# A change to a kernel

A Trainium2 kernel in Tile. Each change is traced through the code before it is run; then its result is given, and at the end why.

## The inputs

From the reference program:

~~~python
D_MODEL = 1024
BATCH = 1
SEQ = 1024
DEPTH = 2
DEC_BATCH = 8
DEC_SEQ = 8
PAST_LEN = 8192
PAGE_SIZE = 128
N_EVEN = (DEPTH + 1) // 2
N_ODD = DEPTH // 2
CONV_A_DIM = 512
CONV_A_WIDTH = 31
LN_EPS = 1e-5
RET_HEADS = 4
RET_QK_DIM = 128
RET_V_DIM = 128
RET_QK = RET_HEADS * RET_QK_DIM
RET_DIM = RET_HEADS * RET_V_DIM
RET_CHUNK = 128
ROPE_BASE = 10000.0
GN_EPS = 1e-5
IN_AB_DIM = 2 * CONV_A_DIM + 2 * RET_QK + 2 * RET_DIM
SPLIT_AB = (CONV_A_DIM, 2 * CONV_A_DIM, 2 * CONV_A_DIM + RET_QK, 2 * CONV_A_DIM + 2 * RET_QK, 2 * CONV_A_DIM + 2 * RET_QK + RET_DIM)
MIX_AB_DIM = CONV_A_DIM + RET_DIM
LRU_DIM = 1024
LRU_BLOCKS = 8
LRU_BLOCK = LRU_DIM // LRU_BLOCKS
LRU_CONV_WIDTH = 4
LRU_C = 8.0
FFN_DIM = 2816
FFN_CONV_WIDTH = 3
RMS_EPS = 1e-6
kernel_name = "hybrid_conformerconv_retention_rglru_convffn_step"
~~~

The reference program's inputs, by name, type and shape:

~~~text
x_prompt: float32 [1, 1024, 1024]
x_sample: float32 [8, 8, 1024]
state_conv_a: float32 [1, 8, 30, 512]
state_ret: float32 [1, 8, 4, 128, 128]
state_lru_conv: float32 [1, 8, 3, 1024]
state_lru_h: float32 [1, 8, 1024]
state_ffn_conv: float32 [2, 8, 2, 5632]
norm_mix: float32 [2, 1024]
norm_ffn: float32 [2, 1024]
norm_final: float32 [1024]
w_in_ab: float32 [1, 1024, 3072]
conv_a_w: float32 [1, 31, 512]
conv_a_b: float32 [1, 512]
ln_a_g: float32 [1, 512]
ln_a_b: float32 [1, 512]
gn_ret_g: float32 [1, 512]
w_out_ab: float32 [1, 1024, 1024]
w_in_c: float32 [1, 1024, 2048]
conv_c_w: float32 [1, 4, 1024]
conv_c_b: float32 [1, 1024]
w_lru_a: float32 [1, 8, 128, 128]
b_lru_a: float32 [1, 1024]
w_lru_x: float32 [1, 8, 128, 128]
b_lru_x: float32 [1, 1024]
lru_lambda: float32 [1, 1024]
w_out_c: float32 [1, 1024, 1024]
w_ffn_up: float32 [2, 1024, 5632]
ffn_conv_w: float32 [2, 3, 5632]
ffn_conv_b: float32 [2, 5632]
w_ffn_down: float32 [2, 2816, 1024]
~~~

## The kernel

This version passes the check below. Parts that the changes do not touch are left out, as marked.

~~~python
from contextlib import ExitStack
import concourse.bass as bass
import concourse.tile as tile
from concourse import mybir
from concourse._compat import with_exitstack
F32 = mybir.dt.float32
F32R = mybir.dt.float32r
AF = mybir.ActivationFunctionType
ALU = mybir.AluOpType
AX = mybir.AxisListType
P = 128
KD = 8
NP = 1024
NS = 64
NT = NP + NS
TT = [(0, 384), (384, 384), (768, 320)]
NFF = 22
EPS_RMS = 1e-6
EPS_LN = 1e-5
PAR = {}
_off = 0
for _name, _cols in (
    ("nmix0", 8), ("nffn0", 8), ("nmix1", 8), ("nffn1", 8), ("nfin", 8),
    ("ca_w", 31 * 4), ("ca_b", 4), ("ln_g", 4), ("ln_b", 4), ("gn_g", 4),
    ("cc_w", 4 * 8), ("cc_b", 8), ("ba", 8), ("bx", 8), ("lam", 8),
    ("fw0", 3 * 44), ("fb0", 44), ("fw1", 3 * 44), ("fb1", 44),
):
    PAR[_name] = _off
    _off += _cols
NPAR = _off
RC_TRI, RC_SM, RC_QD, RC_COL = 0, 128, 192, 192 + 512
NRC = RC_COL + 16
def weight_order():
# ... lines 34 to 36 left out
    for h in range(4):
        o += [("ab", 12 + h), ("ab", 16 + h), ("ab", 8 + h)]
        if h < 2:
            o += [("ab", 2 + h), ("ab", 6 + h)]
        else:
            o += [("ab", 20 + 2 * (h - 2)), ("ab", 21 + 2 * (h - 2))]
    o += [("oabB", 2), ("oabB", 3), ("oabA", 2), ("oabA", 3)] + [("oab", m) for m in range(4)]
    o += ffn_order(0)
    o += [("c", 8), ("c", 9), ("c", 0)]
    for i in range(1, 8):
        if i + 1 < 8:
            o.append(("c", 8 + i + 1))
        o.append(("c", i))
    o += [("oc", m) for m in range(8)]
    o += ffn_order(1)
    return o
def ffn_order(l):
    o = []
    for p in range(NFF):
        o += [("up%d" % l, p), ("up%d" % l, NFF + p)]
        if p % 2 == 0 and 2 <= p <= NFF - 4:
            o += [("dn%d" % l, p - 2), ("dn%d" % l, p - 1)]
    o += [("dn%d" % l, q) for q in range(NFF - 4, NFF)]
    return o
ORDER = weight_order()
@with_exitstack
def hybrid_step(ctx: ExitStack, tc: tile.TileContext, I, O):
    nc = tc.nc
    gammas = [1.0 - 2.0 ** (-5.0 - h) for h in range(4)]
    const = ctx.enter_context(tc.tile_pool(name="const", bufs=1))
    big = ctx.enter_context(tc.tile_pool(name="big", bufs=1))
    wpool = ctx.enter_context(tc.tile_pool(name="wpool", bufs=5))
    rawp = ctx.enter_context(tc.tile_pool(name="rawp", bufs=2))
    tmpp = ctx.enter_context(tc.tile_pool(name="tmpp", bufs=5))
    small = ctx.enter_context(tc.tile_pool(name="small", bufs=2))
    mmp = ctx.enter_context(tc.tile_pool(name="mmp", bufs=6, space=bass.MemoryType.PSUM))
    axp = ctx.enter_context(tc.tile_pool(name="axp", bufs=2, space=bass.MemoryType.PSUM))
    dramp = ctx.enter_context(tc.tile_pool(name="dramp", bufs=1, space=bass.MemoryType.DRAM))
    par = const.tile([P, NPAR], F32, name="par")
    ident = const.tile([P, P], F32, name="ident")
    epst = const.tile([P, 3], F32, name="epst")
    X = big.tile([P, KD, NT], F32, name="X")
    HH = big.tile([P, KD, NT], F32R, name="HH")
    HL = big.tile([P, KD, NT], F32R, name="HL")
    def pc(name, j):
        c = PAR[name] + j
        return par[:, c:c + 1]
    state = {"loaded": 0, "next": 0}
    wtiles = {}
    def load_to(n):
        while state["loaded"] < min(n, len(ORDER)):
            i = state["loaded"]
            raw = rawp.tile([P, 1024], F32, tag="raw", name="raw")
            nc.sync.dma_start(raw, I["w"][i])
            ws = wpool.tile([P, 2, KD, P], F32R, tag="ws", name="ws")
            whi = ws[:, 0].rearrange("p k f -> p (k f)")
            nc.scalar.activation(whi, raw, AF.Copy)
            nc.vector.tensor_tensor(ws[:, 1].rearrange("p k f -> p (k f)"), raw, whi.bitcast(F32), ALU.subtract)
            wtiles[i] = ws
            state["loaded"] += 1
    def get_w(key, ahead=4):
        i = state["next"]
        assert ORDER[i] == key, (ORDER[i], key)
        state["next"] += 1
        load_to(i + 1 + ahead)
        return wtiles.pop(i)
    def mm_tile(w, t):
        t0, n = TT[t]
        ps = mmp.tile([P, 512], F32, tag="mm", name="mm")
        last = KD - 1
        for k in range(KD):
            nc.tensor.matmul(ps[:, :n], w[:, 0, k], HH[:, k, t0:t0 + n], start=(k == 0), stop=False)
            nc.tensor.matmul(ps[:, :n], w[:, 0, k], HL[:, k, t0:t0 + n], start=False, stop=False)
            nc.tensor.matmul(ps[:, :n], w[:, 1, k], HH[:, k, t0:t0 + n], start=False, stop=(k == last))
        return ps
    def mm_group(ws, t):
        t0, n = TT[t]
        pss = [mmp.tile([P, 512], F32, tag="mm", name="mm") for _ in ws]
        for k in range(KD):
            for w, ps in zip(ws, pss):
                nc.tensor.matmul(ps[:, :n], w[:, 0, k], HH[:, k, t0:t0 + n], start=(k == 0), stop=False)
                nc.tensor.matmul(ps[:, :n], w[:, 1, k], HH[:, k, t0:t0 + n], start=False, stop=False)
                nc.tensor.matmul(ps[:, :n], w[:, 0, k], HL[:, k, t0:t0 + n], start=False, stop=(k == KD - 1))
        return pss
    def split(hi, lo, src):
        nc.scalar.activation(hi, src, AF.Copy)
        nc.vector.tensor_tensor(lo, src, hi.bitcast(F32), ALU.subtract)
    def rstd_bcast(acc, n, scale, eps_col):
        offs = [c * P for c in range(n // P)]
        if n % P:
            offs.append(n - P)
        nch = len(offs)
        pss = axp.tile([P, 512], F32, tag="ax", name="ax")
        for c, o in enumerate(offs):
            nc.tensor.transpose(pss[:, c * P:(c + 1) * P], acc[:, o:o + P], ident)
        r = small.tile([P, 4], F32, tag="r", name="r")
        nc.vector.tensor_reduce(r[:, :nch], pss[:, :nch * P].rearrange("p (c f) -> p c f", f=P), AX.X, ALU.add)
        nc.scalar.activation(r[:, :nch], r[:, :nch], AF.Sqrt, bias=epst[:, eps_col:eps_col + 1], scale=scale)
        nc.vector.reciprocal(r[:, :nch], r[:, :nch])
        psb = axp.tile([P, 512], F32, tag="ax", name="ax")
        for c, o in enumerate(offs):
            skip = 0 if c == 0 else max(0, offs[c - 1] + P - o)
            if skip:
                nc.tensor.transpose(psb[:, o + skip:o + P], r[skip:P, c:c + 1].to_broadcast([P - skip, P]),
                                    ident[skip:P, skip:P])
            else:
                nc.tensor.transpose(psb[:, o:o + P], r[:, c:c + 1].to_broadcast([P, P]), ident)
        return psb
    def rmsnorm(t, g, final=False):
        t0, n = TT[t]
        if final:
            step = 2 if t == 2 else 4
        acc = tmpp.tile([P, 512], F32, tag="tmp", name="acc")
        for m in range(KD):
            if m == 0:
                nc.scalar.activation(acc[:, :n], X[:, m, t0:t0 + n], AF.Square)
            else:
                sq = tmpp.tile([P, 512], F32, tag="tmp", name="sq")
                nc.scalar.activation(sq[:, :n], X[:, m, t0:t0 + n], AF.Square)
                nc.vector.tensor_tensor(acc[:, :n], acc[:, :n], sq[:, :n], ALU.add)
        psb = rstd_bcast(acc, n, 1.0 / 1024, 0)
        for m in range(KD):
            if final:
                nc.vector.scalar_tensor_tensor(X[:, m, t0:t0 + n], X[:, m, t0:t0 + n], pc(g, m), psb[:, :n],
                                               ALU.mult, ALU.mult)
                if m % step == step - 1:
                    nc.sync.dma_start(O["y"][:, m + 1 - step:m + 1, t0:t0 + n], X[:, m + 1 - step:m + 1, t0:t0 + n])
                continue
            hn = tmpp.tile([P, 512], F32, tag="tmp", name="hn")
            nc.vector.scalar_tensor_tensor(hn[:, :n], X[:, m, t0:t0 + n], pc(g, m), psb[:, :n], ALU.mult, ALU.mult)
            split(HH[:, m, t0:t0 + n], HL[:, m, t0:t0 + n], hn[:, :n])
    spill = [dramp.tile([P, KD, TT[t][1]], F32, name="spill%d" % t) for t in range(3)]
    def spill_x(t):
        t0, n = TT[t]
        nc.sync.dma_start(spill[t], X[:, :, t0:t0 + n])
    def unspill_x(t, m0=0, nm=4):
        t0, n = TT[t]
        nc.sync.dma_start(X[:, m0:m0 + nm, t0:t0 + n], spill[t][:, m0:m0 + nm])
    def out_proj(key, norm_g):
        NE = 3
        ws = []
        for m in range(NE):
            w = get_w((key, m))
            for t in range(3):
                t0, n = TT[t]
                ps = mm_tile(w, t)
                nc.vector.tensor_tensor(X[:, m, t0:t0 + n], X[:, m, t0:t0 + n], ps[:, :n], ALU.add)
        for m in range(NE, KD):
            ws.append(get_w((key, m), ahead=KD - 1 - m))
        for t in range(3):
            t0, n = TT[t]
            for m in range(NE, KD):
                ps = mm_tile(ws[m - NE], t)
                nc.vector.tensor_tensor(X[:, m, t0:t0 + n], X[:, m, t0:t0 + n], ps[:, :n], ALU.add)
            rmsnorm(t, norm_g)
    def half_mm(w, half, q, t):
        t0, n = TT[t]
        wv = w.rearrange("p e (k c) f -> p e k c f", c=2)
        for c in range(2):
            m = 2 * q + c
            ps = mmp.tile([P, 512], F32, tag="mm", name="mm")
            for k in range(4):
                kk = 4 * half + k
                nc.tensor.matmul(ps[:, :n], wv[:, 0, k, c], HH[:, kk, t0:t0 + n], start=(k == 0), stop=False)
                nc.tensor.matmul(ps[:, :n], wv[:, 1, k, c], HH[:, kk, t0:t0 + n], start=False, stop=False)
                nc.tensor.matmul(ps[:, :n], wv[:, 0, k, c], HL[:, kk, t0:t0 + n], start=False, stop=(k == 3))
            nc.vector.tensor_tensor(X[:, m, t0:t0 + n], X[:, m, t0:t0 + n], ps[:, :n], ALU.add)
    def ffn(l, norm_next, final):
        up, dn = "up%d" % l, "dn%d" % l
        fw, fb = "fw%d" % l, "fb%d" % l
        NE = 1026 + 80
        NY = NE - 2
        with ExitStack() as es:
            fp = es.enter_context(tc.tile_pool(name="ffn%d" % l, bufs=3))
            fst = fp.tile([P, 44, 18], F32, tag="fst", name="fst", bufs=1)
            nc.sync.dma_start(fst[:, :, 2:18], I["st_ffn"][l])
            def pair(p):
                tiles = (p, NFF + p)
                Z = []
                wts = []
                for f in tiles:
                    z = fp.tile([P, NE], F32, tag="Z", name="Z", bufs=3)
# ... lines 219 to 236 left out
            def act(tiles, Z):
                Y = []
                for j, f in enumerate(tiles):
                    z = Z[j]
                    y = fp.tile([P, NY], F32, tag="Y", name="Y", bufs=2)
# ... lines 242 to 251 left out
                a = fp.tile([P, 2, NT], F32R, tag="A", name="A", bufs=4)
# ... lines 253 to 260 left out
            def down(p0, acts, last):
                nq = len(acts)
                wd = [get_w((dn, p0 + q), ahead=4) for q in range(nq)]
                order = [(t, m) for t in range(3) for m in range(KD)] if last else \
                        [(t, m) for m in range(KD) for t in range(3)]
                for t, m in order:
                    t0, n = TT[t]
                    ps = mmp.tile([P, 512], F32, tag="mm", name="mm")
                    for q in range(nq):
                        a, w = acts[q], wd[q]
                        nc.tensor.matmul(ps[:, :n], w[:, 0, m], a[:, 0, t0:t0 + n], start=(q == 0), stop=False)
                        nc.tensor.matmul(ps[:, :n], w[:, 0, m], a[:, 1, t0:t0 + n], start=False, stop=False)
                        nc.tensor.matmul(ps[:, :n], w[:, 1, m], a[:, 0, t0:t0 + n], start=False, stop=(q == nq - 1))
                    nc.vector.tensor_tensor(X[:, m, t0:t0 + n], X[:, m, t0:t0 + n], ps[:, :n], ALU.add)
                    if last and m == KD - 1:
                        rmsnorm(t, norm_next, final)
                        if not final:
                            spill_x(t)
            pend = []
            for p in range(NFF):
                tz = pair(p)
                if p % 2 == 0 and 2 <= p <= NFF - 4:
                    down(p - 2, pend, False)
                    pend = []
                pend.append(act(*tz))
            nc.sync.dma_start(O["ffn"][l], fst)
            down(NFF - 4, pend, True)
    def bass_pad(y, NY):
        b = y[:, 1026:1026 + 78]
        full = b[:, 0:70].rearrange("p (b s) -> p b s", s=10)
        ap = full[:, :, 0:8]
        new = [list(x) for x in ap.ap]
        new[1][1] = 8
        return bass.AP(tensor=ap.tensor, offset=ap.offset, ap=new)
    def even_mixer():
        with ExitStack() as es:
            ep = es.enter_context(tc.tile_pool(name="even", bufs=1))
            cs = ep.tile([P, 2, NT], F32, name="cs")
            nc.sync.dma_start(cs, I["cs"])
            rc = ep.tile([P, NRC], F32, name="rc")
            nc.sync.dma_start(rc, I["rc"])
            Qm = ep.tile([P, 8, 64], F32, name="Qm")
            nc.gpsimd.memset(Qm, 0.0)
            M = X
            def glu(i0, tmajor):
                tiles = (i0,) if not tmajor else (0, 1)
                U, US, W = {}, {}, {}
                for i in tiles:
                    U[i] = ep.tile([P, 30 + NP], F32, tag="U", name="U", bufs=2)
                    US[i] = ep.tile([P, 8, 38], F32, tag="US", name="US", bufs=2)
                    nc.gpsimd.memset(U[i][:, 0:30], 0.0)
                    nc.sync.dma_start(US[i][:, :, 0:30], I["st_conv_a"][:, i])
                    W[i] = (get_w(("ab", i), ahead=4 if i > 1 else 3 - 2 * i), get_w(("ab", 4 + i), ahead=4 if i != 0 else 2))
                for t in range(3):
                    for i in tiles:
                        t0, n = TT[t]
                        psl = mm_tile(W[i][0], t)
                        psg = mm_tile(W[i][1], t)
                        sig = tmpp.tile([P, 512], F32, tag="tmp", name="sig")
                        nc.scalar.activation(sig[:, :n], psg[:, :n], AF.Sigmoid)
                        if t < 2:
                            nc.vector.tensor_tensor(U[i][:, 30 + t0:30 + t0 + n], sig[:, :n], psl[:, :n], ALU.mult)
                        else:
                            nc.vector.tensor_tensor(U[i][:, 30 + t0:30 + NP], sig[:, :256], psl[:, :256], ALU.mult)
                            nc.vector.tensor_tensor(US[i][:, :, 30:38],
                                                    sig[:, 256:320].rearrange("p (b s) -> p b s", s=8),
                                                    psl[:, 256:320].rearrange("p (b s) -> p b s", s=8), ALU.mult)
                for i in tiles:
                    nc.sync.dma_start(O["p_conv_a"][:, i], U[i][:, NP:NP + 30])
                    nc.sync.dma_start(O["s_conv_a"][:, i], US[i][:, :, 8:38])
                    pr = tc.cur_priority
                    tc.cur_priority = pr + 600
                    cv = M[:, i, 0:NP]
                    cvs = M[:, i, NP:NT].rearrange("p (b s) -> p b s", s=8)
                    for j in range(31):
                        wj = pc("ca_w", j * 4 + i)
                        if j == 0:
                            nc.vector.tensor_scalar(cv, U[i][:, 0:NP], wj, pc("ca_b", i), ALU.mult, ALU.add)
                            nc.vector.tensor_scalar(cvs, US[i][:, :, 0:8], wj, pc("ca_b", i), ALU.mult, ALU.add)
                        else:
                            nc.vector.scalar_tensor_tensor(cv, U[i][:, j:j + NP], wj, cv, ALU.mult, ALU.add)
                            nc.vector.scalar_tensor_tensor(cvs, US[i][:, :, j:j + 8], wj, cvs, ALU.mult, ALU.add)
                    tc.cur_priority = pr
            def rope(ps, t, dst):
                t0, n = TT[t]
                sw = tmpp.tile([P, 512], F32, tag="tmp", name="sw")
                nc.scalar.activation(sw[0:64, :n], ps[64:128, :n], AF.Copy)
                nc.scalar.activation(sw[64:128, :n], ps[0:64, :n], AF.Copy)
                nc.vector.tensor_tensor(dst, ps[:, :n], cs[:, 0, t0:t0 + n], ALU.mult)
                nc.vector.tensor_tensor(sw[:, :n], sw[:, :n], cs[:, 1, t0:t0 + n], ALU.mult)
                nc.vector.tensor_tensor(dst, dst, sw[:, :n], ALU.add)
            def head_proj(h):
                K = ep.tile([P, NT], F32, tag="K", name="K", bufs=1)
                V = ep.tile([P, NT], F32, tag="V", name="V", bufs=1)
                Q = M[:, 4 + h]
                S0 = ep.tile([P, 8, P], F32, tag="S0", name="S0", bufs=1)
                nc.sync.dma_start(S0, I["st_ret"][h])
                w = get_w(("ab", 12 + h))
                for t in range(3):
                    t0, n = TT[t]
                    rope(mm_tile(w, t), t, K[:, t0:t0 + n])
                w = get_w(("ab", 16 + h))
                for t in range(3):
                    t0, n = TT[t]
                    nc.scalar.activation(V[:, t0:t0 + n], mm_tile(w, t)[:, :n], AF.Copy)
                w = get_w(("ab", 8 + h))
                for t in range(3):
                    t0, n = TT[t]
                    rope(mm_tile(w, t), t, Q[:, t0:t0 + n])
                qd = rc[:, RC_QD + h * P:RC_QD + (h + 1) * P]
                Qp = Q[:, 0:NP].rearrange("p (c i) -> p c i", i=P)
                nc.vector.tensor_tensor(Qp, Qp, qd[:, None, :].to_broadcast([P, 8, P]), ALU.mult)
                Qs = Q[:, NP:NT].rearrange("p (b s) -> p b s", s=8)
                nc.vector.tensor_tensor(Qs, Qs, qd[:, None, 0:8].to_broadcast([P, 8, 8]), ALU.mult)
                return Q, K, V, S0
            def aux():
                return axp.tile([P, 512], F32, tag="ax", name="ax")
            def retention(h, Q, K, V, S0):
                col = lambda j: rc[:, RC_COL + 4 * h + j:RC_COL + 4 * h + j + 1]
                vtm = ep.tile([P, 9, P], F32, tag="vtm", name="vtm")
                ktm = ep.tile([P, 9, P], F32, tag="ktm", name="ktm")
                scm = ep.tile([P, 9, P], F32, tag="scm", name="scm")
                S = ep.tile([P, 8, P], F32, tag="S", name="S")
                nm = small.tile([P, 9], F32, tag="nm", name="nm")
                ss = small.tile([P, 9], F32, tag="ss", name="ss")
                def center(po, c0, n, rows):
                    nmv = nm[:rows, c0:c0 + n]
                    nc.vector.tensor_reduce(nmv, po[:rows, :n * P].rearrange("p (c v) -> p c v", v=P), AX.X, ALU.add)
                    nc.vector.tensor_scalar(nmv, nmv, -1.0 / 128, None, ALU.mult)
                    for q in range(n):
                        c = c0 + q
                        nc.scalar.activation(scm[:rows, c], po[:rows, q * P:(q + 1) * P], AF.Identity,
                                             bias=nm[:rows, c:c + 1])
                        junk = tmpp.tile([P, 512], F32, tag="tmp", name="junk")
                        nc.scalar.activation(junk[:rows, :P], scm[:rows, c], AF.Square, accum_out=ss[:rows, c:c + 1])
# ... lines 396 to 455 left out
                vbd = ep.tile([64, 8, P], F32, tag="V", name="vbd", bufs=1)
# ... lines 457 to 466 left out
                rg = small.tile([P, 9], F32, tag="rg", name="rg")
# ... lines 468 to 480 left out
                nc.tensor.transpose(pt[:, 0:64], scm[:64, 8], ident[:64, :64])
                nc.scalar.activation(Q[:, NP:NT], pt[:, 0:64], AF.Copy, scale=pc("gn_g", h))
            def gate(h):
                w = get_w(("ab", 20 + h))
                for t in range(3):
                    t0, n = TT[t]
                    ps = mm_tile(w, t)
                    sg = ep.tile([P, 384], F32, tag="sg", name="sg", bufs=2)
                    nc.scalar.activation(sg[:, :n], ps[:, :n], AF.Silu)
                    nc.vector.tensor_tensor(M[:, 4 + h, t0:t0 + n], M[:, 4 + h, t0:t0 + n], sg[:, :n], ALU.mult)
            def layernorm(t):
                t0, n = TT[t]
                chunks = [(o, min(P, n - o)) for o in range(0, n, P)]
                nm = small.tile([P, 3], F32, tag="lnm", name="lnm")
                ss = small.tile([P, 3], F32, tag="lss", name="lss")
                xt = []
                for c, (o, w) in enumerate(chunks):
                    pt = aux()
                    for i in range(4):
                        nc.tensor.transpose(pt[:w, i * P:(i + 1) * P], M[:, i, t0 + o:t0 + o + w], ident)
                    x = tmpp.tile([P, 512], F32, tag="tmp", name="xt")
                    nc.scalar.activation(x[:w], pt[:w], AF.Copy, accum_out=nm[:w, c:c + 1])
                    nc.vector.tensor_scalar(nm[:w, c:c + 1], nm[:w, c:c + 1], -1.0 / 512, None, ALU.mult)
                    junk = tmpp.tile([P, 512], F32, tag="tmp", name="junk")
                    nc.scalar.activation(junk[:w], pt[:w], AF.Square, bias=nm[:w, c:c + 1], accum_out=ss[:w, c:c + 1])
                    xt.append(x)
                nf = n // P
                nc.scalar.activation(ss[:, :nf], ss[:, :nf], AF.Sqrt, bias=epst[:, 1:2], scale=1.0 / 512)
                if n % P:
                    nc.scalar.activation(ss[:64, nf:nf + 1], ss[:64, nf:nf + 1], AF.Sqrt, bias=epst[:64, 1:2],
                                         scale=1.0 / 512)
                for c, (o, w) in enumerate(chunks):
                    nc.vector.reciprocal(ss[:w, c:c + 1], ss[:w, c:c + 1])
                    nc.vector.tensor_scalar(xt[c][:w], xt[c][:w], nm[:w, c:c + 1], ss[:w, c:c + 1], ALU.add, ALU.mult)
                for i in range(4):
                    pt = aux()
                    for c, (o, w) in enumerate(chunks):
                        nc.tensor.transpose(pt[:, o:o + w], xt[c][:w, i * P:(i + 1) * P], ident[:w, :w])
                    nc.scalar.activation(M[:, i, t0:t0 + n], pt[:, :n], AF.Silu, bias=pc("ln_b", i), scale=pc("ln_g", i))
            bm = ep.tile([64, 8], F32, name="bm")
            nc.sync.dma_start(bm, I["bm"])
            glu(0, True)
            for h in range(4):
                qkv = head_proj(h)
                retention(h, *qkv)
                if h < 2:
                    glu(2 + h, False)
                else:
                    gate(2 * (h - 2))
                    gate(2 * (h - 2) + 1)
            def prep_b(t):
                t0, n = TT[t]
                for k in (4, 5, 6, 7):
                    split(HH[:, k, t0:t0 + n], HL[:, k, t0:t0 + n], M[:, k, t0:t0 + n])
            def prep_a(t):
                t0, n = TT[t]
                layernorm(t)
                for k in range(4):
                    split(HH[:, k, t0:t0 + n], HL[:, k, t0:t0 + n], M[:, k, t0:t0 + n])
            for t in range(3):
                prep_b(t)
                unspill_x(t, 4)
            for q in (2, 3):
                w = get_w(("oabB", q))
                for t in range(3):
                    half_mm(w, 1, q, t)
            for t in range(3):
                prep_a(t)
                unspill_x(t, 0)
        for q in (2, 3):
            w = get_w(("oabA", q))
            for t in range(3):
                half_mm(w, 0, q, t)
        ws = [get_w(("oab", m)) for m in range(4)]
        for t in range(3):
            t0, n = TT[t]
            for m in range(4):
                ps = mm_tile(ws[m], t)
                nc.vector.tensor_tensor(X[:, m, t0:t0 + n], X[:, m, t0:t0 + n], ps[:, :n], ALU.add)
            rmsnorm(t, "nffn0")
    def odd_mixer():
        with ExitStack() as es:
            op = es.enter_context(tc.tile_pool(name="odd", bufs=1))
            M = X
            lw = op.tile([P, 2, 2, KD, P], F32R, name="lw")
            for q in range(2):
                raw = rawp.tile([P, 1024], F32, tag="raw", name="raw")
                nc.sync.dma_start(raw, I["w_lru"][q])
                whi = lw[:, q, 0].rearrange("p k f -> p (k f)")
                nc.scalar.activation(whi, raw, AF.Copy)
                nc.vector.tensor_tensor(lw[:, q, 1].rearrange("p k f -> p (k f)"), raw, whi.bitcast(F32), ALU.subtract)
            sti = op.tile([P, KD, 32], F32, name="sti")
            nc.sync.dma_start(sti, I["st_lru"])
            sto = op.tile([P, KD, 36], F32, name="sto")
            c1 = op.tile([P, 8], F32, name="c1")
            tz = op.tile([P, 8], F32, name="tz")
            tu = op.tile([P, 8], F32, name="tu")
            tw = op.tile([P, 8], F32, name="tw")
            hb = op.tile([P, 16], F32, name="hb")
            lam = par[:, PAR["lam"]:PAR["lam"] + 8]
            v = nc.vector
            v.tensor_scalar(hb, par[:, PAR["ba"]:PAR["ba"] + 16], 0.5, None, ALU.mult)
            v.tensor_scalar(tu, lam, -1.0, None, ALU.mult)
            v.tensor_tensor(tw, tu, lam, ALU.min)
            nc.scalar.activation(tw, tw, AF.Exp)
            v.tensor_scalar(tz, tw, 2.0, None, ALU.add)
            v.reciprocal(tz, tz)
            v.tensor_tensor(tz, tz, tw, ALU.mult)
            v.tensor_tensor(tw, tz, tz, ALU.mult)
            v.tensor_scalar(c1, tw, 1.0 / 19, 1.0 / 17, ALU.mult, ALU.add)
            for q in (15, 13, 11, 9, 7, 5, 3, 1):
                v.tensor_tensor(c1, c1, tw, ALU.mult)
                v.tensor_scalar(c1, c1, 1.0 / q, None, ALU.add)
            v.tensor_tensor(c1, c1, tz, ALU.mult)
            v.tensor_scalar(tu, tu, 0.0, None, ALU.max)
            v.scalar_tensor_tensor(c1, c1, 2.0, tu, ALU.mult, ALU.add)
            v.tensor_scalar(c1, c1, -4.0, None, ALU.mult)
            NR = 3 + NP + 88
            NX = NR - 3
            def rec(i):
                R = op.tile([P, NR], F32, tag="R", name="R", bufs=2)
                Rs = R[:, 3 + NP:].rearrange("p (b s) -> p b s", s=11)
                nc.gpsimd.memset(R[:, 0:3], 0.0)
                nc.gpsimd.tensor_copy(Rs[:, :, 0:3], sti[:, i, 0:24].rearrange("p (b s) -> p b s", s=3))
                w = get_w(("c", 8 + i))
                for t in range(3):
                    t0, n = TT[t]
                    ps = mm_tile(w, t)
                    if t < 2:
                        nc.scalar.activation(R[:, 3 + t0:3 + t0 + n], ps[:, :n], AF.Copy)
                    else:
                        nc.scalar.activation(R[:, 3 + t0:3 + NP], ps[:, :256], AF.Copy)
                        nc.scalar.activation(Rs[:, :, 3:11], ps[:, 256:320].rearrange("p (b s) -> p b s", s=8), AF.Copy)
                nc.gpsimd.tensor_copy(sto[:, i, 0:3], R[:, NP:NP + 3])
                nc.gpsimd.tensor_copy(sto[:, i, 3:27].rearrange("p (b s) -> p b s", s=3), Rs[:, :, 8:11])
                xe = op.tile([P, NX], F32, tag="xe", name="xe", bufs=1)
                v.tensor_scalar(xe, R[:, 0:NX], pc("cc_w", i), pc("cc_b", i), ALU.mult, ALU.add)
                for j in range(1, 4):
                    v.scalar_tensor_tensor(xe, R[:, j:j + NX], pc("cc_w", 8 * j + i), xe, ALU.mult, ALU.add)
                xc = op.tile([P, 2, NT], F32R, tag="xc", name="xc", bufs=1)
                ts_ = sample_view(xe)
                nc.scalar.activation(xc[:, 0, :NP], xe[:, :NP], AF.Copy)
                nc.scalar.activation(xc[:, 0, NP:].rearrange("p (b s) -> p b s", s=8), ts_, AF.Copy)
                v.tensor_tensor(xc[:, 1, :NP], xe[:, :NP], xc[:, 0, :NP].bitcast(F32), ALU.subtract)
                v.tensor_tensor(xc[:, 1, NP:].rearrange("p (b s) -> p b s", s=8), ts_,
                                xc[:, 0, NP:].bitcast(F32).rearrange("p (b s) -> p b s", s=8), ALU.subtract)
                A = op.tile([P, NT], F32, tag="A", name="A", bufs=1)
                G = op.tile([P, NT], F32, tag="G", name="G", bufs=1)
                B = op.tile([P, NT], F32, tag="B", name="B", bufs=1)
                for t in range(3):
                    t0, n = TT[t]
                    for q, dst in ((0, A), (1, G)):
                        ps = axp.tile([P, 512], F32, tag="ax", name="ax")
                        nc.tensor.matmul(ps[:, :n], lw[:, q, 0, i], xc[:, 0, t0:t0 + n], start=True, stop=False)
                        nc.tensor.matmul(ps[:, :n], lw[:, q, 0, i], xc[:, 1, t0:t0 + n], start=False, stop=False)
                        nc.tensor.matmul(ps[:, :n], lw[:, q, 1, i], xc[:, 0, t0:t0 + n], start=False, stop=True)
                        nc.scalar.activation(dst[:, t0:t0 + n], ps[:, :n], AF.Tanh, bias=hb[:, 8 * q + i:8 * q + i + 1],
                                             scale=0.5)
                nc.scalar.activation(A, A, AF.Exp, bias=c1[:, i:i + 1], scale=c1[:, i:i + 1])
                nc.scalar.activation(B, A, AF.Square)
                v.tensor_scalar(B, B, 1.0, -0.25, ALU.min, ALU.mult)
                nc.scalar.activation(B, B, AF.Sqrt, bias=epst[:, 2:3])
                v.scalar_tensor_tensor(G[:, :NP], G[:, :NP], 1.0, xe[:, :NP], ALU.add, ALU.mult)
                Gs = G[:, NP:].rearrange("p (b s) -> p b s", s=8)
                v.scalar_tensor_tensor(Gs, Gs, 1.0, ts_, ALU.add, ALU.mult)
                v.tensor_tensor(G, G, B, ALU.mult)
                hs = M[:, i]
                v.tensor_tensor_scan(hs[:, :NP], A[:, :NP], G[:, :NP], 0.0, ALU.mult, ALU.add)
                for b in range(8):
                    s = slice(NP + 8 * b, NP + 8 * b + 8)
                    v.tensor_tensor_scan(hs[:, s], A[:, s], G[:, s], sti[:, i, 24 + b:25 + b], ALU.mult, ALU.add)
                nc.gpsimd.tensor_copy(sto[:, i, 27:28], hs[:, NP - 1:NP])
                nc.gpsimd.tensor_copy(sto[:, i, 28:36], hs[:, NP + 7:NT:8])
            def sample_view(xe):
                ap = xe[:, 3 + NP:3 + NP + 77].rearrange("p (b s) -> p b s", s=11)[:, :, 0:8]
                new = [list(x) for x in ap.ap]
                new[1][1] = 8
                return bass.AP(tensor=ap.tensor, offset=ap.offset, ap=new)
            def gate(i):
                w = get_w(("c", i))
                for t in range(3):
                    t0, n = TT[t]
                    ps = mm_tile(w, t)
                    sg = op.tile([P, 384], F32, tag="sg", name="sg", bufs=2)
                    nc.scalar.activation(sg[:, :n], ps[:, :n], AF.Gelu_apprx_tanh)
                    v.tensor_tensor(M[:, i, t0:t0 + n], M[:, i, t0:t0 + n], sg[:, :n], ALU.mult)
            rec(0)
            for i in range(8):
                if i + 1 < 8:
                    rec(i + 1)
                gate(i)
            nc.sync.dma_start(O["lru"], sto)
            for t in range(3):
                t0, n = TT[t]
                for k in range(KD):
                    split(HH[:, k, t0:t0 + n], HL[:, k, t0:t0 + n], M[:, k, t0:t0 + n])
                unspill_x(t, 0, KD)
        out_proj("oc", "nffn1")
    nc.sync.dma_start(par, I["par"])
    for t in range(3):
        t0, n = TT[t]
        nc.sync.dma_start(X[:, :, t0:t0 + n], I["x"][:, :, t0:t0 + n])
        if t == 0:
            nc.sync.dma_start(ident, I["ident"])
            load_to(2)
    nc.vector.memset(epst[:, 0:1], EPS_RMS)
    nc.vector.memset(epst[:, 1:2], EPS_LN)
    nc.vector.memset(epst[:, 2:3], 0.25)
    for t in range(3):
        rmsnorm(t, "nmix0")
        spill_x(t)
    even_mixer()
    ffn(0, "nmix1", False)
    odd_mixer()
    ffn(1, "nfin", True)
    assert state["next"] == len(ORDER)
_OUTS = {
    "y": (P, KD, NT),
    "p_conv_a": (P, 4, 30),
    "s_conv_a": (P, 4, 8, 30),
    "p_ret": (4, P, P),
    "s_ret": (4, P, 8, P),
    "lru": (P, KD, 36),
    "ffn": (2, P, 44, 18),
}
def _constants():
# ... lines 707 to 709 left out
    pos = np.concatenate([np.arange(NP), np.tile(8192 + np.arange(8), 8)]).astype(f32)
    ang = (inv[:, None] * pos[None, :]).astype(np.float64)
    cos, sin = np.cos(ang).astype(f32), np.sin(ang).astype(f32)
    cs = np.stack([np.concatenate([cos, cos]), np.concatenate([-sin, sin])], 1)
    rc = np.zeros((P, NRC), f32)
    i = np.arange(P)
    rc[:, RC_TRI:RC_TRI + P] = i[None, :] >= i[:, None]
    s = np.arange(64)
    rc[:64, RC_SM:RC_SM + 64] = (s[None, :] >= s[:, None]) & (s[None, :] // 8 == s[:, None] // 8)
    scale = 128.0 ** -0.5
    for h in range(4):
        g = 1.0 - 2.0 ** (-5.0 - h)
        rc[:, RC_QD + h * P:RC_QD + (h + 1) * P] = (g ** (i + 1.0))[None, :]
        c = RC_COL + 4 * h
        rc[:, c] = scale * g ** -(i + 1.0)
        rc[:, c + 1] = scale * g ** (127.0 - i)
        rc[:64, c + 2] = scale * g ** -(s % 8 + 1.0)
        rc[:64, c + 3] = scale * g ** (7.0 - s % 8)
    ident = np.eye(P, dtype=f32)
    bm = (s[:, None] // 8 == np.arange(8)[None, :]).astype(f32)
    return {"cs": cs, "rc": rc, "ident": ident, "bm": bm}
def _layout(a):
    import numpy as np
    def cols(v, n):
        return v.reshape(n, P).T
    def rows(w):
        return w.reshape(KD, P, -1)
    src = {
        "oab": a["w_out_ab"][0], "ab": a["w_in_ab"][0], "c": a["w_in_c"][0], "oc": a["w_out_c"][0],
        "up0": a["w_ffn_up"][0], "up1": a["w_ffn_up"][1], "dn0": a["w_ffn_down"][0], "dn1": a["w_ffn_down"][1],
    }
    w = np.empty((len(ORDER), P, 1024), np.float32)
    for i, (key, f) in enumerate(ORDER):
        if key.startswith("dn"):
            w[i] = src[key][f * P:(f + 1) * P]
# ... lines 745 to 771 left out
def build(shapes):
    import concourse.bacc as bacc
    nc = bacc.Bacc("TRN2", target_bir_lowering=False, num_devices=1, dynamic_dma_scratch_size=1024)
    I = {n: nc.dram_tensor("in_" + n, s, F32, kind="ExternalInput").ap() for n, s in shapes.items()}
    O = {n: nc.dram_tensor("out_" + n, s, F32, kind="ExternalOutput").ap() for n, s in _OUTS.items()}
    with tile.TileContext(nc) as tc:
        hybrid_step(tc, I, O)
    return nc
# ... lines 780 to 807 left out
~~~

## The check

Each version is built for the chip and then run in the instruction-level simulator with its race detector on. The run must end, and the outputs must be finite and agree with the reference within bounds. A version can fail by a data race, a semaphore race, a deadlock, NaN or inf, wrong values, a read of memory that it has not written, or a refusal by the build. The simulator fills memory that was never written with NaN and refuses most reads of bytes that still belong to an earlier tile. Tile gives a tile its slot at its first write; tiles of one tag take their slots in the order in which the code first writes them, while other ready work may be reordered; a deadlock over slots is found when the kernel is built.

## Change 1, to the kernel above

~~~diff
--- before.py
+++ after.py
@@ -17,6 +17,7 @@
 NFF = 22
 EPS_RMS = 1e-6
 EPS_LN = 1e-5
+NWARM = 20
 PAR = {}
 _off = 0
 for _name, _cols in (
@@ -314,8 +315,7 @@
                 for t in range(3):
                     for i in tiles:
                         t0, n = TT[t]
-                        psl = mm_tile(W[i][0], t)
-                        psg = mm_tile(W[i][1], t)
+                        psl, psg = mm_group(W[i], t)
                         sig = tmpp.tile([P, 512], F32, tag="tmp", name="sig")
                         nc.scalar.activation(sig[:, :n], psg[:, :n], AF.Sigmoid)
                         if t < 2:
@@ -597,20 +597,30 @@
             v.tensor_scalar(c1, c1, -4.0, None, ALU.mult)
             NR = 3 + NP + 88
             NX = NR - 3
-            def rec(i):
-                R = op.tile([P, NR], F32, tag="R", name="R", bufs=2)
-                Rs = R[:, 3 + NP:].rearrange("p (b s) -> p b s", s=11)
-                nc.gpsimd.memset(R[:, 0:3], 0.0)
-                nc.gpsimd.tensor_copy(Rs[:, :, 0:3], sti[:, i, 0:24].rearrange("p (b s) -> p b s", s=3))
-                w = get_w(("c", 8 + i))
+            def rec_mm(tiles):
+                Rt, W = {}, {}
+                for i in tiles:
+                    R = op.tile([P, NR], F32, tag="R", name="R", bufs=2)
+                    Rs = R[:, 3 + NP:].rearrange("p (b s) -> p b s", s=11)
+                    nc.gpsimd.memset(R[:, 0:3], 0.0)
+                    nc.gpsimd.tensor_copy(Rs[:, :, 0:3], sti[:, i, 0:24].rearrange("p (b s) -> p b s", s=3))
+                    Rt[i] = R
+                    W[i] = get_w(("c", 8 + i))
                 for t in range(3):
                     t0, n = TT[t]
-                    ps = mm_tile(w, t)
-                    if t < 2:
-                        nc.scalar.activation(R[:, 3 + t0:3 + t0 + n], ps[:, :n], AF.Copy)
-                    else:
-                        nc.scalar.activation(R[:, 3 + t0:3 + NP], ps[:, :256], AF.Copy)
-                        nc.scalar.activation(Rs[:, :, 3:11], ps[:, 256:320].rearrange("p (b s) -> p b s", s=8), AF.Copy)
+                    pss = mm_group([W[i] for i in tiles], t)
+                    for i, ps in zip(tiles, pss):
+                        R = Rt[i]
+                        Rs = R[:, 3 + NP:].rearrange("p (b s) -> p b s", s=11)
+                        if t < 2:
+                            nc.scalar.activation(R[:, 3 + t0:3 + t0 + n], ps[:, :n], AF.Copy)
+                        else:
+                            nc.scalar.activation(R[:, 3 + t0:3 + NP], ps[:, :256], AF.Copy)
+                            nc.scalar.activation(Rs[:, :, 3:11], ps[:, 256:320].rearrange("p (b s) -> p b s", s=8),
+                                                 AF.Copy)
+                return [Rt[i] for i in tiles]
+            def rec_chain(i, R):
+                Rs = R[:, 3 + NP:].rearrange("p (b s) -> p b s", s=11)
                 nc.gpsimd.tensor_copy(sto[:, i, 0:3], R[:, NP:NP + 3])
                 nc.gpsimd.tensor_copy(sto[:, i, 3:27].rearrange("p (b s) -> p b s", s=3), Rs[:, :, 8:11])
                 xe = op.tile([P, NX], F32, tag="xe", name="xe", bufs=1)
@@ -664,10 +674,13 @@
                     sg = op.tile([P, 384], F32, tag="sg", name="sg", bufs=2)
                     nc.scalar.activation(sg[:, :n], ps[:, :n], AF.Gelu_apprx_tanh)
                     v.tensor_tensor(M[:, i, t0:t0 + n], M[:, i, t0:t0 + n], sg[:, :n], ALU.mult)
-            rec(0)
-            for i in range(8):
+            R0, R1 = rec_mm([0, 1])
+            rec_chain(0, R0)
+            rec_chain(1, R1)
+            gate(0)
+            for i in range(1, 8):
                 if i + 1 < 8:
-                    rec(i + 1)
+                    rec_chain(i + 1, *rec_mm([i + 1]))
                 gate(i)
             nc.sync.dma_start(O["lru"], sto)
             for t in range(3):
@@ -676,13 +689,22 @@
                     split(HH[:, k, t0:t0 + n], HL[:, k, t0:t0 + n], M[:, k, t0:t0 + n])
                 unspill_x(t, 0, KD)
         out_proj("oc", "nffn1")
+    warm = const.tile([P, 640], F32R, name="warm")
+    nc.vector.memset(warm.bitcast(F32), 0.0)
+    psw = axp.tile([P, 512], F32, tag="ax", name="ax")
+    for _ in range(NWARM):
+        nc.tensor.matmul(psw, warm[:, 512:640], warm[:, :512], start=True, stop=True)
+    t0, n = TT[0]
+    for m in range(0, KD, 2):
+        nc.sync.dma_start(X[:, m:m + 2, t0:t0 + n], I["x"][:, m:m + 2, t0:t0 + n])
+    nc.sync.dma_start(ident, I["ident"])
     nc.sync.dma_start(par, I["par"])
-    for t in range(3):
-        t0, n = TT[t]
-        nc.sync.dma_start(X[:, :, t0:t0 + n], I["x"][:, :, t0:t0 + n])
-        if t == 0:
-            nc.sync.dma_start(ident, I["ident"])
-            load_to(2)
+    load_to(2)
+    t0, n = TT[1]
+    nc.sync.dma_start(X[:, :, t0:t0 + n], I["x"][:, :, t0:t0 + n])
+    load_to(4)
+    t0, n = TT[2]
+    nc.sync.dma_start(X[:, :, t0:t0 + n], I["x"][:, :, t0:t0 + n])
     nc.vector.memset(epst[:, 0:1], EPS_RMS)
     nc.vector.memset(epst[:, 1:2], EPS_LN)
     nc.vector.memset(epst[:, 2:3], 0.25)
~~~

### Trace

1. The diff, hunk by hunk.
 - New constant `NWARM = 20`.
 - `glu`: the two `mm_tile` calls become one `mm_group(W[i], t)`. This touches PSUM tag "mm" (6 slots) and two `ws` tiles.
 - `rec(i)` is split into `rec_mm(tiles)` and `rec_chain(i, R)`. This touches tag "R" (2 slots), tag "ws" (5 slots), "mm", `sto` and `sti`.
 - The driver becomes `rec_mm([0, 1])`, two chains, `gate(0)`, then a loop from 1.
 - Preamble: new tile `warm` [128, 640] F32R in `const`, a memset, 20 matmuls into one "ax" bank, and loads of X tile 0 in four pieces. `ident` now comes before `par`, and `load_to(2)` and `load_to(4)` sit between the X loads.

2. `glu` values. For t=0, n=384, k=0, `mm_group` starts `ps0` with w0 hi times HH, adds w0 lo times HH and hi times HL, then does the same for w1 into `ps1`. The last trip, k=7, ends each with `stop=True`. Are two groups open in one bank? Each tile is [128, 512] fp32, 2048 bytes, which is a whole bank. The Trainium skill's PSUM page states that `first_mm` clears bits only within the bank it writes, so neither start disturbs the other group. The returned order [linear, gate] matches `psl, psg`, and only the order of summing differs from `mm_tile`. The rest of `glu` is printed and unchanged.

3. Weight order. `ORDER` holds ("c",8), ("c",9), ("c",0), then (10,1), (11,2), up to (15,6), then 7. The new calls take c8 and c9 in `rec_mm([0, 1])`, c0 in `gate(0)`, c10 and c1 for i=1, c13 and c4 for i=4, and only c7 for i=7. Each assert in `get_w` holds.

4. Does holding two weights stall tag "ws"? Let c8 have index s. `get_w(c8)` loads through s+4, and `get_w(c9)` loads through s+5, the sixth tile for five slots. The first write of s+5 needs the release of s. That release needs the matmuls of c8 and c9, both already in slots. Those matmuls need "mm" slots, which are drained by copies into R0 and R1. None of these depends on s+5, and ready work may pass the blocked write. No cycle forms.

5. Tag "R". R0 and R1 fill the two slots. R2's first write is the memset in `rec_mm([2])`, and needs R0's last reader, which is in `rec_chain(0, R0)`: the `xe` taps and the `sto` copies. These come earlier in the code and need nothing from R2. R3 waits on R1's chain, which also precedes it. For i=7 nothing new is taken. `rec_chain` rebuilds `Rs` from the same `R`, and `rec_chain(i + 1, *rec_mm([i + 1]))` unpacks a one-element list. Columns 0:3 come from the memset, the prompt columns from the t<2 and 256-wide copies, and the samples from `sti` and the last copy. Every column of R is written before the taps read it.

6. Single-slot tags `xe`, `xc`, `A`, `G`, `B`. The chain for 1 follows the chain for 0 in full, and `gate(0)` reads only `M[:, 0]`, written by chain 0's scans. These slots are released by instructions that precede the next writer.

7. Preamble data. `for m in range(0, KD, 2)` loads m pairs 0, 2, 4, 6 over columns 0:384. The next loads give all m for 384:768 and 768:1088, so X is complete. `par` and `ident` are both loaded before `rmsnorm`. `load_to(2)` and `load_to(4)` need four `ws` slots and cycle two `raw` slots, each released by its own split. The later `get_w` continues from `loaded` = 4.

8. Warm matmuls. The memset writes all 640 columns before `warm[:, 512:640]` (128 by 128) and `warm[:, :512]` are read. The output is one full bank of 512 fp32 columns, each matmul has `start=True`, and nothing reads `psw`. All 20 are on TensorE, whose matmuls complete in program order by the skill's TensorE page, and "ax" has another slot meanwhile. Data is not at risk here.

9. Does `warm` fit? It takes 640·4 = 2560 bytes per partition in `const`, a pool open for the whole kernel. Bytes without any padding:
 - `par`: columns 40+124+16+32+32+352 = 596, 2384 bytes. `ident` 512, `epst` 12. Sum 2908.
 - `X`, `HH`, `HL`: 8·1088·4 = 34816 each, 104448.
 - `wpool`: 5·(2·8·128·4) = 40960. `rawp`: 2·4096 = 8192. `tmpp`: 5·2048 = 10240.
 - `small`: 2·(16+36+36+36+12+12) = 296.
 Running total 167044.

10. The largest inner pool is the ffn one: `fst` 44·18·4 = 3168; `Z` 3·1106·4 = 13272; `Y` 2·1104·4 = 8832; `A` 4·(2·1088·4) = 34816. Sum 60088. The total before the change is 227132.

11. The SBUF page of the skill gives 224 KiB active per partition, 229376 bytes. The default 16 KiB scratch would leave about 208 KiB, which the passing kernel already exceeds; `dynamic_dma_scratch_size=1024` explains that. With 1024 kept back, about 228,200 remain, so the old total fits with about 1,100 bytes to spare. The new total is 227132 + 2560 = 229692, which is about 1,500 bytes over that budget and 316 over the full 229376 even with no scratch and no padding. Left-out lines of `act` can only add tiles.

12. Can another pool lend the room? The ffn pool is opened inside `hybrid_step` while `const`, `big`, `wpool`, `rawp`, `tmpp` and `small` are all still open, and no tag or `bufs` shrinks in the diff. `warm` has its own name in a `bufs=1` pool, so it shares no slot. The even and odd pools total roughly 57 to 58 KB from printed tiles and do not set the maximum.

13. Weighing. The group order, R rotation and weight lookahead close. The space overrun does not depend on any schedule, and is met before the simulator runs: the forecast is that the build finds no space when the ffn pool is laid out beside the enlarged `const`.

Verdict before the run: the build refuses it (chance of passing: 6 in 100).

### Result

The version was refused by the build.

~~~text
ValueError: Not enough space for pool "even" with 56.96875 kb per partition, max_allocated=0 in MemoryType.SB. There was 56.90625 kb per partition left
  Pool allocated at kernel.py:298
  line 808, in kernel: nc = build({n: v.shape for n, v in arrays.items()})
  line 800, in build: hybrid_step(tc, I, O)
~~~

## Trying a fix

Steps 9 to 11 found the overrun from `warm`. The message meets it earlier, at pool "even": 56.96875 kb wanted, 56.90625 kb left, 64 bytes short. The 2560 bytes must be returned before any inner pool opens, so a scoped pool should hold `warm`; trimming 64 bytes would leave "ffn0" short.

~~~diff
--- before.py
+++ after.py
@@ -690,9 +690,10 @@
                 unspill_x(t, 0, KD)
         out_proj("oc", "nffn1")
-    warm = const.tile([P, 640], F32R, name="warm")
-    nc.vector.memset(warm.bitcast(F32), 0.0)
-    psw = axp.tile([P, 512], F32, tag="ax", name="ax")
-    for _ in range(NWARM):
-        nc.tensor.matmul(psw, warm[:, 512:640], warm[:, :512], start=True, stop=True)
+    with tc.tile_pool(name="warmp", bufs=1) as warmp:
+        warm = warmp.tile([P, 640], F32R, name="warm")
+        nc.vector.memset(warm.bitcast(F32), 0.0)
+        psw = axp.tile([P, 512], F32, tag="ax", name="ax")
+        for _ in range(NWARM):
+            nc.tensor.matmul(psw, warm[:, 512:640], warm[:, :512], start=True, stop=True)
     t0, n = TT[0]
     for m in range(0, KD, 2):
~~~

With `warmp` closed before `even_mixer`, the room returns to 59.40625 kb. That holds "even" at 56.96875 kb and the printed "ffn0" tiles at 60088 bytes, about 58.68 kb, as in the passing kernel. Bytes reused by "even" must wait for the 20 matmuls, which need nothing from it. The remaining risk is a fault hidden behind the refusal, such as a slot cycle over the paired weights or a rule on F32R operands. Chance of passing: 87 in 100.

The patched version passed the check.

The run confirms that the check passes with `warm` in a scoped pool; the patched version was not run on a chip. The patch cures the fault and drops nothing of the change, but later tiles on the freed bytes wait for the warm matmuls. "The 2560 bytes must be returned" is too strong: by the printed tiles, slots rounded to 32 bytes, 672 could stay beside "ffn0", a margin not run.

## Why change 1 failed

A tile with a tag of its own in a `bufs=1` pool of the outer `ctx` stack keeps its own bytes until the kernel ends, even when its last reader is in the preamble. Every mixer and ffn pool must fit beside it. Before the change, `const` held only `par`, `ident` and `epst`, and the room left over was enough for each inner pool. Those pools open in turn, so they share that room.

On a chip. The build refuses this version, so no program exists and nothing reaches a chip.

The trace in hindsight. Step 9 decided it with the bytes of `warm` in the always-open `const`, and step 11 drew the overrun. Step 13 is false where it says "when the ffn pool is laid out": pool "even" is opened first and already does not fit. Step 12 set that pool aside because it does "not set the maximum"; that is true, but it does not decide which pool fails first. With slots rounded to 32 bytes, the ffn pool needs 60160 bytes for its printed tiles, so it would also have failed later (not run). The sums 167044, 60088 and 229692 recount correctly without padding. Step 11's remark on `act` rests on left-out lines. The refusal does not test steps 2 and 4 to 8; the patched version, which keeps those parts, passed.

To carry over. When a change adds a tile to a pool that is still open when later pools open, subtract the bytes that it adds to that pool (none where the slots of its tag are already large enough) from what each later pool finds left, with slot rounding, in the order in which the pools open. The first pool that no longer fits is where the build stops, even if a later one is larger.
